# A change to a kernel

A Trainium2 kernel in raw Bass for eight cores. Each change is traced through the code before it is run; then its result is given, and at the end why.

## The inputs

From the reference program:

~~~python
D_MODEL = 2048
BATCH = 8
SEQ = 2048
DEPTH = 1
SSM_WIDTH = D_MODEL // 2
SSM_GROUP = 16
SSM_GROUPS = SSM_WIDTH // SSM_GROUP
SSM_STATE = 64
DT_MIN = 1e-3
DT_MAX = 1e-1
CONV_WIDTH = D_MODEL // 2
CONV_K = 3
D_FF = 5504
EPS = 1e-6
IN_COLS = SSM_WIDTH + 3 * CONV_WIDTH + 2 * D_MODEL
kernel_name = "hybrid_s5_shortconv_macaron_block"
def setup_inputs(seed: int = 0) -> dict:
    key = jax.random.key(seed)
    ks = jax.random.split(key, 32)
    f32 = jnp.float32
    D, F, W, CW, G, N, C = D_MODEL, D_FF, SSM_WIDTH, CONV_WIDTH, SSM_GROUPS, SSM_STATE, SSM_GROUP
    def nrm(k, shape, scale):
        return jax.random.normal(k, shape, f32) * scale
    def gain(k, n):
        return 1.0 + 0.02 * jax.random.normal(k, (n,), f32)
    return {
        "x": jax.random.normal(ks[0], (BATCH, SEQ, D), f32),
        "ffn1_norm": gain(ks[1], D),
        "ffn1_w_gate": nrm(ks[2], (D, F), D ** -0.5),
        "ffn1_w_up": nrm(ks[3], (D, F), D ** -0.5),
        "ffn1_w_down": nrm(ks[4], (F, D), F ** -0.5),
        "mix_norm": gain(ks[5], D),
        "w_in": nrm(ks[6], (D, IN_COLS), D ** -0.5),
        "ssm_lambda_re": -0.5 + 0.01 * jax.random.normal(ks[7], (G, N), f32),
        "ssm_lambda_im": math.pi * jnp.broadcast_to(jnp.arange(N, dtype=f32), (G, N))
                         + 0.01 * jax.random.normal(ks[8], (G, N), f32),
        "ssm_log_dt": jax.random.uniform(ks[9], (G,), f32, math.log(DT_MIN), math.log(DT_MAX)),
        "ssm_b_re": nrm(ks[10], (G, N, C), (2 * C) ** -0.5),
        "ssm_b_im": nrm(ks[11], (G, N, C), (2 * C) ** -0.5),
        "ssm_c_re": nrm(ks[12], (G, C, N), N ** -0.5),
        "ssm_c_im": nrm(ks[13], (G, C, N), N ** -0.5),
        "ssm_d": nrm(ks[14], (W,), 1.0),
        "ssm_w_glu": nrm(ks[15], (W, W), W ** -0.5),
        "ssm_b_glu": nrm(ks[16], (W,), 0.01),
        "ssm_w_out": nrm(ks[17], (W, D), W ** -0.5),
        "conv_w": nrm(ks[18], (CONV_K, CW), CONV_K ** -0.5),
        "conv_b": nrm(ks[19], (CW,), 0.01),
        "conv_w_out": nrm(ks[20], (CW, D), CW ** -0.5),
        "w_o": nrm(ks[21], (D, D), D ** -0.5),
        "ffn2_norm": gain(ks[22], D),
        "ffn2_w_gate": nrm(ks[23], (D, F), D ** -0.5),
        "ffn2_w_up": nrm(ks[24], (D, F), D ** -0.5),
        "ffn2_w_down": nrm(ks[25], (F, D), F ** -0.5),
        "final_norm": gain(ks[26], D),
    }
~~~

## The kernel

This version passes the check below. Parts that the changes do not touch are left out, as marked.

~~~python
import numpy as np
import concourse.bass as bass
import concourse.mybir as mybir
from concourse.bass_utils import run_bass_kernel_spmd
F32 = mybir.dt.float32
BF16 = mybir.dt.bfloat16
AF = mybir.ActivationFunctionType
ALU = mybir.AluOpType
D = 2048
S = 2048
FF = 5504
NF = FF // 128
CH = 1024
NCH = S // CH
NT = CH // 128
L = 8
NM = CH // L
W = 1024
G = 64
TWO_PI = float(2 * np.pi)
MAGIC = 12582912.0
class T:
# ... lines 23 to 33 left out
    def __init__(self, off, size, tiles):
        self.off = off
        self.size = size
        self.tiles = tiles
        self.dead = False
class Prog:
    ENG = ("pe", "act", "dve", "pool", "sp")
    EPOCH = 30000
# ... lines 42 to 49 left out
    def newsem(self, name):
        h = self.nc.alloc_semaphore(name=name)
        self.sems.append(h)
        return len(self.sems) - 1
    def _engev(self, e):
        if self.esem[e] is None or self.ecnt[e] >= self.EPOCH:
            self.esem[e] = self.newsem(f"s_{e}_{len(self.sems)}")
            self.ecnt[e] = 0
        self.ecnt[e] += 1
        return (self.esem[e], self.ecnt[e])
    def _waits(self, eng, reads, writes):
        evs = {}
        for t in reads:
# ... lines 63 to 74 left out
        for s, v in evs.items():
# ... lines 76 to 79 left out
            seen[s] = v
            waits.append((s, v))
        return waits
    def _commit(self, ev, reads, writes):
# ... lines 84 to 87 left out
        for t in reads:
            if t.r.get(s, 0) < v:
                t.r[s] = v
    def op(self, eng, fn, reads=(), writes=()):
        waits = self._waits(eng, reads, writes)
        ev = self._engev(eng)
        self.q[eng].append((waits, fn, (ev[0], 1)))
        self._commit(ev, reads, writes)
        return ev
    def dma(self, eng, fn, reads=(), writes=(), sem_tile=None):
        waits = self._waits(eng, reads, writes)
        st = sem_tile if sem_tile is not None else (writes[0] if writes else reads[0])
        if st.name not in self.dsems:
            self.dsems[st.name] = [self.newsem(f"d_{st.name}"), 0]
        rec = self.dsems[st.name]
        rec[1] += 16
        ev = (rec[0], rec[1])
        self.q[eng].append((waits, fn, (rec[0], 16)))
        self._commit(ev, reads, writes)
        return ev
    def wait_all(self, eng, evs):
        waits = []
        seen = self.seen[eng]
        for s, v in evs:
            if seen.get(s, 0) >= v:
                continue
            seen[s] = v
            waits.append((s, v))
        self.q[eng].append((waits, None, None))
    def emit(self):
        sems = self.sems
        with self.nc.Block() as block:
            def mk(e):
                def body(eng):
                    for waits, fn, inc in self.q[e]:
                        for s, v in waits:
                            eng.wait_ge(sems[s], v)
                        if fn is not None:
                            ins = fn(eng)
# ... lines 127 to 134 left out
C_G1, C_GM, C_G2, C_CW, C_CB, C_SD, C_BG, C_SC2PI = 0, 16, 32, 48, 72, 80, 88, 96
WT = 2048
NB = 16
SWB = 4 * 192 + 4 * 128 + 4 * 256
TBM = NM + 1
def build():
    nc = bass.Bass("TRN2", target_bir_lowering=False)
    P = Prog(nc)
    def din(name, shape, dt=F32):
        return nc.dram_tensor(name, list(shape), dt, kind="ExternalInput").ap()
    def dscr(name, shape, dt):
        return nc.dram_tensor(name, list(shape), dt, kind="Internal").ap()
# ... lines 147 to 163 left out
    iota_d = din("iota", [128, TBM])
    out = nc.dram_tensor("out", [S, D], F32, kind="ExternalOutput").ap()
# ... lines 166 to 171 left out
    x_t = x.rearrange("(c m j) d -> c j m d", c=NCH, j=L)
    out_t = out.rearrange("(c m j) d -> c j m d", c=NCH, j=L)
    Thd = [[T(None, f"hd{i}_{j}") for j in range(4)] for i in range(2 * NT)]
    T_I = [T(None, f"swI{q}") for q in range(8)]
    T_O = [T(None, f"swO{q}") for q in range(8)]
    T_Tp = T(None, "swT")
    T_TAB = [T(None, f"tabd{b}") for b in range(NB)]
# ... lines 179 to 181 left out
    SBB = (nc.sbuf_base + 63) // 64 * 64
    SBE = nc.sbuf_usable_end
    fence = nc.sbuf_tensor("fence", [128, SBE - SBB - 64], mybir.dt.uint8).__enter__()
    handles = {}
    regions = []
    def alloc(name, shape, dt, off, subs=1):
        n = 1
        for s_ in shape[1:]:
            n *= s_
        nbytes = n * (2 if dt == BF16 else 4)
        assert off % 32 == 0 and SBB + off + nbytes <= SBE, (name, off, nbytes)
        key = (name, off, tuple(shape), dt)
        if key not in handles:
            nm = name.rstrip("0123456789_")
            handles[key] = nc.alloc_sbuf_tensor_at(nm, list(shape), dt, offset=SBB + off)
        h = handles[key]
        deps = {}
        keep = []
        for r in regions:
            if r.off < off + nbytes and off < r.off + r.size:
                r.dead = True
                for o in r.tiles:
                    if o.w is not None and deps.get(o.w[0], 0) < o.w[1]:
                        deps[o.w[0]] = o.w[1]
                    for s_, v in o.r.items():
                        if deps.get(s_, 0) < v:
                            deps[s_] = v
                if r.off >= off and r.off + r.size <= off + nbytes:
                    continue
            keep.append(r)
        tiles = [T(h, name if subs == 1 else f"{name}.{i}") for i in range(subs)]
        for t in tiles:
            t.r = dict(deps)
        reg = Region(off, nbytes, tiles)
        for t in tiles:
            t.reg = reg
        keep.append(reg)
        regions[:] = keep
        return tiles[0] if subs == 1 else (h, tiles)
    pb = []
    for i in range(8):
        t = nc.psum_tensor(f"pb{i}", [128, 512], F32).__enter__()
        pb.append(T(t, f"pb{i}"))
    NSLOT = 7
    O_UT = [0, 32768]
    O_RING = 65536
    O_C = O_RING + NSLOT * 4096
    O_VEC, O_IDB, O_CST, O_STAT, O_SM, O_ZC = O_C, O_C + 512, O_C + 768, O_C + 832, O_C + 1088, O_C + 1088 + 7 * 256
    O_A = O_ZC + 64
    assert O_A % 32 == 0
    O_ACT = O_A
    O_SG = O_A + NF * 2048
    O_XQ = O_SG + 4096
    O_HROW = O_XQ + 4096
    O_RES = [O_HROW + 8192 + 2048 * i for i in range(4)] + [O_HROW + 2048 * i for i in range(4)]
    ring = [alloc(f"ring{i}", [128, WT], BF16, O_RING + 4096 * i) for i in range(NSLOT)]
    vec = alloc("vecs", [128, 128], F32, O_VEC)
    identb = alloc("identb", [128, 128], BF16, O_IDB)
    cst = alloc("cst", [128, 4], F32, O_CST)
    stat_h, Tstat = alloc("stat", [128, 64], F32, O_STAT, subs=4)
    sm_h, Tsm = alloc("small", [128, 7, G], F32, O_SM, subs=7)
    I_R, I_INIT, I_LAST, I_COSL, I_SINL, I_T6, I_T7 = range(7)
    zc_h, Tzc = alloc("zcar", [128, 8, 2], F32, O_ZC, subs=8)
    def smv(i):
        return sm_h[:, i, :]
    def col(c):
        return vec.ap[:, c:c + 1]
    class WS:
        def __init__(self):
            self.loads = []
            self.issued = 0
            self.cur = 0
            self.rel = 0
        def add(self, src, n=WT):
            self.loads.append((src, n))
        def pump(self):
            while self.issued < len(self.loads) and self.issued < self.rel + NSLOT:
                src, n = self.loads[self.issued]
                t = ring[self.issued % NSLOT]
                P.dma("pool", lambda e, t=t, src=src, n=n: e.dma_start(out=t.ap[:, 0:n], in_=src, max_dma_last_dim=8192), writes=[t])
                self.issued += 1
        def get(self):
            self.pump()
            t = ring[self.cur % NSLOT]
            assert self.cur < self.issued
            self.cur += 1
            return t
        def done(self, n=1):
            self.rel += n
            self.pump()
    ws = WS()
    DCH = [(k, min(4, NF - k)) for k in range(0, NF, 4)]
# ... lines 274 to 303 left out
    side = []
    def tick(n=1):
        for _ in range(n):
            for g in list(side):
                try:
                    next(g)
                except StopIteration:
                    side.remove(g)
    def drain_side():
        while side:
            tick()
    class Rot:
        def __init__(self, banks):
            self.banks = banks
            self.k = 0
        def next(self):
            b = pb[self.banks[self.k % len(self.banks)]]
            self.k += 1
            return b
    uT = [None, None]
    def new_uT(c):
        uT[c] = alloc(f"uT{c}", [128, 16, CH], BF16, O_UT[c], subs=NT)
    def rstd_ops(k, col0=0):
        st = Tstat[k]
        b = 16 * k
        P.op("act", lambda e: e.activation(out=stat_h[:, b + 1:b + 2], in_=stat_h[:, b:b + 1], func=AF.Sqrt, scale=1.0 / D, bias=cst.ap[:, 0:1]),
             reads=[st, cst], writes=[st])
        P.op("dve", lambda e: e.reciprocal(out=stat_h[:, b + 2:b + 3], in_=stat_h[:, b + 1:b + 2]), reads=[st], writes=[st])
        return stat_h[:, b + 2:b + 3]
    ncnt = [0]
    def hsrc(c, i, src, c0=0, cw=D):
        if src == "x":
            return x_t[c, i][:, c0:c0 + cw], []
        r0 = (c * NT + i) * 128
        return h_d[r0:r0 + 128, c0:c0 + cw], Thd[c * NT + i][c0 // 512:(c0 + cw) // 512]
    def norm_gen(c, src, gcol0, gap=2, first=False):
        new_uT(c)
        uh, ut = uT[c]
        for i in range(NT):
            if first and i % 2:
                hr = alloc("hrowb", [128, D], F32, O_HROW + 8192)
            else:
                hr = alloc("hrow", [128, D], F32, O_HROW)
            ap, rd = hsrc(c, i, src)
            P.dma("sp", lambda e, hr=hr, ap=ap: e.dma_start(out=hr.ap[:], in_=ap), reads=rd, writes=[hr])
            for _ in range(gap):
                yield
            xq = alloc("xqb" if first and i % 2 else "xq", [128, D], BF16, O_SG if first and i % 2 else O_XQ)
            k = ncnt[0] % 4
            ncnt[0] += 1
            st = Tstat[k]
            if first and i % 2 == 0:
                P.op("dve", lambda e, hr=hr, xq=xq, k=k: e.scalar_tensor_tensor(out=xq.ap[:], in0=hr.ap[:], scalar=1.0, in1=hr.ap[:], op0=ALU.mult, op1=ALU.mult,
                                                                               accum_out=stat_h[:, 16 * k:16 * k + 1]),
                     reads=[hr], writes=[xq, st])
            else:
                P.op("act", lambda e, hr=hr, xq=xq, k=k: e.activation(out=xq.ap[:], in_=hr.ap[:], func=AF.Square, accum_out=stat_h[:, 16 * k:16 * k + 1]),
                     reads=[hr], writes=[xq, st])
            rs = rstd_ops(k)
            P.op("act", lambda e, hr=hr, xq=xq, rs=rs: e.activation(out=xq.ap[:], in_=hr.ap[:], func=AF.Copy, scale=rs), reads=[hr, st], writes=[xq])
            for _ in range(gap):
                yield
            for half in range(2):
                bank = pb[6 + half]
                pv = bank.ap[:].bitcast(BF16)
                for q in range(8):
                    kc = half * 8 + q
                    P.op("pe", lambda e, pv=pv, q=q, kc=kc, xq=xq: e.transpose(pv[:, q * 128:(q + 1) * 128], xq.ap[:, kc * 128:(kc + 1) * 128], identb.ap[:]),
                         reads=[xq, identb], writes=[bank])
                g0 = gcol0 + half * 8
                P.op("dve", lambda e, pv=pv, half=half, i=i, g0=g0: e.tensor_tensor(
                        out=uh[:, half * 8:(half + 1) * 8, i * 128:(i + 1) * 128],
                        in0=pv.rearrange("p (k m) -> p k m", k=8),
                        in1=vec.ap[:, g0:g0 + 8].unsqueeze(2).broadcast_to([128, 8, 128]), op=ALU.mult),
                     reads=[bank, vec], writes=[ut[i]])
            if gap:
                yield
    def mm_group(bank, wt, wofs, rhs, n, rd):
        for kc in range(n):
            P.op("pe", lambda e, kc=kc: e.matmul(bank.ap[:], wt.ap[:, wofs + kc * 128:wofs + (kc + 1) * 128], rhs(kc), start=(kc == 0), stop=(kc == n - 1)),
                 reads=[wt] + rd(kc), writes=[bank])
    def u_rhs(c, h):
        uh, ut = uT[c]
        return (lambda kc: uh[:, kc, h * 512:(h + 1) * 512]), (lambda kc: ut[4 * h:4 * h + 4])
    out_evs = []
    def down(c, nf, chunks, lhs, res_src, scale, final=False):
        hfin = []
        if final:
            gf = alloc("gfin", [128, D], F32, O_SG)
            P.dma("sp", lambda e: e.dma_start(out=gf.ap[:], in_=gfin_d), writes=[gf])
            for i in range(NT):
                hfin.append(alloc(f"hfin{i}", [128, D], F32, 8192 * i))
            stf_h, Tstf = alloc("statf", [128, 64], F32, O_STAT, subs=NT)
        for j in range(4):
            res = []
            for i in range(NT):
                t = alloc(f"res{i}", [128, 512], F32, O_RES[i])
                ap, rd = hsrc(c, i, res_src, j * 512, 512)
                P.dma("sp", lambda e, t=t, ap=ap: e.dma_start(out=t.ap[:], in_=ap), reads=rd, writes=[t])
                res.append(t)
            for ck, (f0, n) in enumerate(chunks):
                wt = ws.get()
                for i in range(NT):
                    for q in range(n):
                        f = f0 + q
                        la, lt = lhs(f)
                        P.op("pe", lambda e, i=i, q=q, la=la, f=f, wt=wt: e.matmul(pb[i].ap[:], la[:, i * 128:(i + 1) * 128], wt.ap[:, q * 512:(q + 1) * 512],
                                                                               start=(f == 0), stop=(f == nf - 1)),
                             reads=lt + [wt], writes=[pb[i]])
                    if ck == len(chunks) - 1:
                        t = res[i]
                        if final:
                            hf = hfin[i]
                            dst = hf.ap[:, j * 512:(j + 1) * 512]
                            P.op("dve", lambda e, i=i, t=t, dst=dst: e.scalar_tensor_tensor(out=dst, in0=pb[i].ap[:], scalar=scale, in1=t.ap[:], op0=ALU.mult, op1=ALU.add),
                                 reads=[pb[i], t], writes=[hf])
                            P.op("act", lambda e, dst=dst, t=t, i=i, j=j: e.activation(out=t.ap[:], in_=dst, func=AF.Square, accum_out=stf_h[:, 8 * i + j:8 * i + j + 1]),
                                 reads=[hf], writes=[t, Tstf[i]])
                            if j == 3:
                                b = 8 * i
                                st = Tstf[i]
                                P.op("dve", lambda e, b=b: e.reduce_sum(out=stf_h[:, b + 4:b + 5], in_=stf_h[:, b:b + 4], axis=mybir.AxisListType.X), reads=[st], writes=[st])
                                P.op("act", lambda e, b=b: e.activation(out=stf_h[:, b + 5:b + 6], in_=stf_h[:, b + 4:b + 5], func=AF.Sqrt, scale=1.0 / D, bias=cst.ap[:, 0:1]),
                                     reads=[st, cst], writes=[st])
                                P.op("dve", lambda e, b=b: e.reciprocal(out=stf_h[:, b + 6:b + 7], in_=stf_h[:, b + 5:b + 6]), reads=[st], writes=[st])
                                rs = stf_h[:, b + 6:b + 7]
                                P.op("dve", lambda e, hf=hf, rs=rs: e.scalar_tensor_tensor(out=hf.ap[:], in0=hf.ap[:], scalar=rs, in1=gf.ap[:], op0=ALU.mult, op1=ALU.mult),
                                     reads=[hf, st, gf], writes=[hf])
                                ev = P.dma("sp", lambda e, hf=hf, i=i: e.dma_start(out=out_t[c, i], in_=hf.ap[:]), reads=[hf], sem_tile=hf)
                                out_evs.append(ev)
                        else:
                            P.op("dve", lambda e, i=i, t=t: e.scalar_tensor_tensor(out=t.ap[:], in0=pb[i].ap[:], scalar=scale, in1=t.ap[:], op0=ALU.mult, op1=ALU.add),
                                 reads=[pb[i], t], writes=[t])
                            r0 = (c * NT + i) * 128
                            P.dma("sp", lambda e, t=t, r0=r0, j=j: e.dma_start(out=h_d[r0:r0 + 128, j * 512:(j + 1) * 512], in_=t.ap[:]),
                                  reads=[t], writes=[Thd[c * NT + i][j]], sem_tile=t)
                ws.done()
    def ffn(c, res_src, lead=0, final=False):
        sg = None
        rot = Rot([0, 1, 2, 3])
        act = [None] * NF
        cnt = 0
        seq = [(f, h) for h in range(2) for f in range(lead)] + [(f, h) for f in range(lead, NF) for h in range(2)]
        slots = {}
        left = {}
        for (f, h) in seq:
            if f not in slots:
                slots[f] = (ws.get(), ws.get())
                left[f] = 2
                act[f] = alloc(f"act{f}", [128, CH], BF16, O_ACT + 2048 * f, subs=2)
            rhs, rd = u_rhs(c, h)
            bg, bu = rot.next(), rot.next()
            mm_group(bg, slots[f][0], 0, rhs, 16, rd)
            tick()
            mm_group(bu, slots[f][1], 0, rhs, 16, rd)
            if sg is None and (lead == 0 or f >= lead):
                sg = [alloc(f"sg{i}", [128, 512], F32, O_SG + 2048 * i) for i in range(2)]
            if sg is not None:
                s_ = sg[cnt % 2]
            else:
                s_ = alloc(f"sgx{cnt % 2}", [128, 512], F32, O_ACT + 2048 * (NF - 4 + cnt % 2))
            P.op("act", lambda e, s_=s_, bg=bg: e.activation(out=s_.ap[:], in_=bg.ap[:], func=AF.Silu), reads=[bg], writes=[s_])
            ah, at = act[f]
            P.op("dve", lambda e, s_=s_, bu=bu, ah=ah, h=h: e.tensor_tensor(out=ah[:, h * 512:(h + 1) * 512], in0=bu.ap[:], in1=s_.ap[:], op=ALU.mult),
                 reads=[bu, s_], writes=[at[h]])
            cnt += 1
            left[f] -= 1
            if left[f] == 0:
                ws.done(2)
            tick()
        drain_side()
        down(c, NF, DCH, lambda f: (act[f][0], act[f][1]), res_src, 0.5, final=final)
    def mixer(c):
        o = O_A
        ya_h, Tya = alloc("ya", [128, 8, CH], BF16, o, subs=16)
        yb_h, Tyb = alloc("yb", [128, 8, CH], BF16, o + 16384, subs=16)
        o += 32768
        O_M2 = o
        def bufs(name, shape, dt, n):
            nonlocal o
            sz = 1
            for s_ in shape[1:]:
                sz *= s_
            sz = (sz * (2 if dt == BF16 else 4) + 31) // 32 * 32
# ... lines 488 to 495 left out
        SW = bufs("SW", [128, SWB], BF16, 2)
        TB = bufs("TB", [128, 2, 4, TBM], F32, 2)
        a1 = bufs("a1_", [128, 4, NM], F32, 2)
        a2 = bufs("a2_", [128, 4, NM], F32, 1)
        Z = bufs("Z", [128, 4, TBM], F32, 2)
# ... lines 501 to 528 left out
                        P.dma("sp", lambda e, tb=tb, r0=r0: e.dma_start(out=vb_d[r0:r0 + 128, :], in_=tb.ap[:]), reads=[tb], writes=[T_vb[cb]], sem_tile=tb)
                        P.dma("sp", lambda e, t=t, r0=r0: e.dma_start(out=v_d[r0:r0 + 128, :], in_=t.ap[:]), reads=[t], writes=[T_v[cb]], sem_tile=t)
# ... lines 531 to 611 left out
            P.dma("sp", lambda e: e.dma_start(out=dst, in_=ys.ap[:]), reads=[ys], writes=[T_y[b]], sem_tile=ys)
        def eld(cb):
            r0 = cb * 128
            P.dma("sp", lambda e: e.dma_start(out=v32.ap[:], in_=v_d[r0:r0 + 128, :]), reads=[T_v[cb]], writes=[v32])
            P.dma("sp", lambda e: e.dma_start(out=yre.ap[:], in_=y_d[r0:r0 + 128, :]), reads=[T_y[2 * cb], T_y[2 * cb + 1]], writes=[yre])
# ... lines 617 to 625 left out
        def at(u, fn):
            todo.setdefault(u, []).append(fn)
# ... lines 628 to 654 left out
        def gate(wt, h, q):
            bk = rot2.next()
            rhs, rd = u_rhs(c, h)
            mm_group(bk, wt, 0, rhs, 16, rd)
            t = sab[q][h]
            P.op("act", lambda e: e.activation(out=t.ap[:], in_=bk.ap[:], func=AF.Sigmoid), reads=[bk], writes=[t])
            tick()
# ... lines 662 to 668 left out
        def merge(i, h):
            mh, mt = mg[i]
            sa, sb_ = sab[0][h], sab[1][h]
            P.op("dve", lambda e: e.tensor_tensor(out=mh[:, h * 512:(h + 1) * 512], in0=sa.ap[:], in1=sb_.ap[:], op=ALU.add), reads=[sa, sb_], writes=[mt[h]])
# ... lines 673 to 714 left out
        down(c, 16, [(k, 4) for k in range(0, 16, 4)], lambda f: (mg[f][0], mg[f][1]), "h", 1.0)
    def final_gen(c):
        gf = alloc("gfin", [128, D], F32, O_UT[0])
        P.dma("sp", lambda e: e.dma_start(out=gf.ap[:], in_=gfin_d), writes=[gf])
        for i in range(NT):
# ... lines 720 to 728 left out
            P.op("act", lambda e, hr=hr, xq=xq, k=k: e.activation(out=xq.ap[:], in_=hr.ap[:], func=AF.Square, accum_out=stat_h[:, 16 * k:16 * k + 1]),
                 reads=[hr], writes=[xq, st])
            rs = rstd_ops(k)
            yield
            P.op("dve", lambda e, hr=hr, rs=rs: e.scalar_tensor_tensor(out=hr.ap[:], in0=hr.ap[:], scalar=rs, in1=gf.ap[:], op0=ALU.mult, op1=ALU.mult),
                 reads=[hr, st, gf], writes=[hr])
            ev = P.dma("sp", lambda e, hr=hr, i=i: e.dma_start(out=out_t[c, i], in_=hr.ap[:]), reads=[hr], sem_tile=hr)
            out_evs.append(ev)
            yield
            yield
    def setup_gen():
        O_S = O_UT[1]
        O_H = O_ACT + 26 * 2048
        ho = [O_H]
        def hb(name, shape):
            n = 4
            for s_ in shape[1:]:
                n *= s_
            t = alloc(name, shape, F32, ho[0])
            ho[0] += (n + 31) // 32 * 32
            assert ho[0] <= O_ACT + (NF - 4) * 2048
            return t
        def dve(fn, rd, wr):
            P.op("dve", fn, reads=rd, writes=wr)
        def tt(o, a, b, op, rd, wr):
            P.op("dve", lambda e: e.tensor_tensor(out=o, in0=a, in1=b, op=op), reads=rd, writes=wr)
        def ts(o, a, s1, s2, op0, op1, rd, wr):
            P.op("dve", lambda e: e.tensor_scalar(out=o, in0=a, scalar1=s1, scalar2=s2, op0=op0, op1=op1), reads=rd, writes=wr)
        lam = hb("lam_s", [128, 3, G])
        iota = hb("iota_s", [128, TBM])
        P.dma("sp", lambda e: e.dma_start(out=lam.ap[:], in_=lam_d), writes=[lam])
        P.dma("sp", lambda e: e.dma_start(out=iota.ap[:], in_=iota_d), writes=[iota])
        dve(lambda e: e.memset(smv(I_INIT), 0.0), [], [Tsm[I_INIT]])
        yield
        dt = hb("dt_s", [128, G])
        ld_ = hb("ld_s", [128, G])
        th = hb("th_s", [128, G])
        ph = hb("ph_s", [128, G])
        t0 = hb("t0_s", [128, G])
        t1 = hb("t1_s", [128, G])
        t2 = hb("t2_s", [128, G])
        fre = hb("fre_s", [128, G])
        fim = hb("fim_s", [128, G])
        E9 = hb("E9", [128, 9, G])
        q9 = hb("q9", [128, 2, 9, G])
        P9 = hb("P9", [128, 2, 9, G])
        lre, lim, ldt = lam.ap[:, 0, :], lam.ap[:, 1, :], lam.ap[:, 2, :]
        P.op("act", lambda e: e.activation(out=dt.ap[:], in_=ldt, func=AF.Exp), reads=[lam], writes=[dt])
        ts(lre, lre, -1e-4, None, ALU.min, ALU.bypass, [lam], [lam])
        tt(ld_.ap[:], lre, dt.ap[:], ALU.mult, [lam, dt], [ld_])
        dve(lambda e: e.scalar_tensor_tensor(out=th.ap[:], in0=lim, scalar=1.0 / TWO_PI, in1=dt.ap[:], op0=ALU.mult, op1=ALU.mult), [lam, dt], [th])
        tt(E9.ap[:], ld_.ap[:].unsqueeze(1).broadcast_to([128, 9, G]), iota.ap[:, 0:9].unsqueeze(2).broadcast_to([128, 9, G]), ALU.mult, [ld_, iota], [E9])
        P.op("act", lambda e: e.activation(out=E9.ap[:], in_=E9.ap[:], func=AF.Exp), reads=[E9], writes=[E9])
        P.op("act", lambda e: e.activation(out=smv(I_R), in_=E9.ap[:, 8, :], func=AF.Copy), reads=[E9], writes=[Tsm[I_R]])
        tt(q9.ap[:, 1], th.ap[:].unsqueeze(1).broadcast_to([128, 9, G]), iota.ap[:, 0:9].unsqueeze(2).broadcast_to([128, 9, G]), ALU.mult, [th, iota], [q9])
        ts(q9.ap[:, 0], q9.ap[:, 1], 0.25, None, ALU.add, ALU.bypass, [q9], [q9])
        q9f = q9.ap[:].rearrange("p a b c -> p (a b c)")
# ... lines 786 to 795 left out
        for (dst, add) in ((I_COSL, 0.25), (I_SINL, 0.0)):
# ... lines 797 to 804 left out
        dve(lambda e: e.reciprocal(out=t0.ap[:], in_=t0.ap[:]), [t0], [t0])
        ts(t1.ap[:], are, -1.0, None, ALU.add, ALU.bypass, [P9], [t1])
        tt(fre.ap[:], t1.ap[:], lre, ALU.mult, [t1, lam], [fre])
        tt(t2.ap[:], aim, lim, ALU.mult, [P9, lam], [t2])
        tt(fre.ap[:], fre.ap[:], t2.ap[:], ALU.add, [fre, t2], [fre])
        tt(fre.ap[:], fre.ap[:], t0.ap[:], ALU.mult, [fre, t0], [fre])
        tt(fim.ap[:], aim, lre, ALU.mult, [P9, lam], [fim])
        tt(t2.ap[:], t1.ap[:], lim, ALU.mult, [t1, lam], [t2])
        tt(fim.ap[:], fim.ap[:], t2.ap[:], ALU.subtract, [fim, t2], [fim])
        tt(fim.ap[:], fim.ap[:], t0.ap[:], ALU.mult, [fim, t0], [fim])
        yield
        Q9 = hb("Q9", [128, 4, 9, G])
        fb = [t.ap[:].unsqueeze(1).broadcast_to([128, 9, G]) for t in (fre, fim)]
        tt(Q9.ap[:, 0], P9.ap[:, 0], fb[0], ALU.mult, [P9, fre], [Q9])
        tt(Q9.ap[:, 2], P9.ap[:, 1], fb[1], ALU.mult, [P9, fim], [Q9])
        tt(Q9.ap[:, 0], Q9.ap[:, 0], Q9.ap[:, 2], ALU.subtract, [Q9], [Q9])
        tt(Q9.ap[:, 1], P9.ap[:, 0], fb[1], ALU.mult, [P9, fim], [Q9])
        tt(Q9.ap[:, 2], P9.ap[:, 1], fb[0], ALU.mult, [P9, fre], [Q9])
        tt(Q9.ap[:, 1], Q9.ap[:, 1], Q9.ap[:, 2], ALU.add, [Q9], [Q9])
        ts(Q9.ap[:, 2:4], Q9.ap[:, 0:2], -1.0, None, ALU.mult, ALU.bypass, [Q9], [Q9])
        yield
        lo, hi = slice(0, 64), slice(64, 128)
        so = [O_S]
        def sb_(name, shape, dt_=F32):
            n = 4 if dt_ == F32 else 2
            for s_ in shape[1:]:
                n *= s_
            t = alloc(name, shape, dt_, so[0])
            so[0] += (n + 31) // 32 * 32
            assert so[0] <= O_S + 32768, name
            return t
        def cp(dst, src, rd, wr):
            P.op("dve", lambda e: e.tensor_copy(out=dst, in_=src), reads=rd, writes=wr)
        CK = sb_("CK", [128, G, 16])
# ... lines 839 to 856 left out
        Osb = sb_("Osb", [128, 4, 2, 16, 8], BF16)
        tmp2 = sb_("stmp2", [128, 4, 16, 8])
        for b in range(NB):
            gs = slice(4 * b, 4 * b + 4)
            for v in range(2):
                def cf(k):
                    return coef[k].ap[:, 1:9, gs].rearrange("p e g -> p g e").unsqueeze(2).broadcast_to([128, 4, 16, 8])
                def cc(k):
                    return Ct.ap[:, gs, k, :].unsqueeze(3).broadcast_to([128, 4, 16, 8])
                tt(tmp1.ap[:], cc(0), cf(2 * v), ALU.mult, [Ct, coef[2 * v]], [tmp1])
                tt(tmp2.ap[:], cc(1), cf(2 * v + 1), ALU.mult, [Ct, coef[2 * v + 1]], [tmp2])
                tt(Osb.ap[:, :, v], tmp1.ap[:], tmp2.ap[:], ALU.add, [tmp1, tmp2], [Osb])
            P.dma("sp", lambda e, b=b: e.dma_start(out=SW_d[:, b, 1280:2304], in_=Osb.ap[:].rearrange("p g v c j -> p (g v c j)")),
                  reads=[Osb], writes=[T_O[b // 2]], sem_tile=Osb)
            yield
        so[0] = base1
        Bt = sb_("Bt_s", [128, G, 2, 16])
        idf = sb_("ident_f", [128, 128])
        aP = sb_("aP", [128, 8, G])
        bP = sb_("bP", [128, 8, G])
        P.dma("sp", lambda e: e.dma_start(out=Bt.ap[:], in_=Bt_d), writes=[Bt])
        P.dma("sp", lambda e: e.dma_start(out=idf.ap[:], in_=ident_d), writes=[idf])
        cp(aP.ap[lo], P9.ap[lo, 0, 0:8], [P9], [aP])
        cp(aP.ap[hi], P9.ap[hi, 1, 0:8], [P9], [aP])
        ts(bP.ap[lo], P9.ap[lo, 1, 0:8], -1.0, None, ALU.mult, ALU.bypass, [P9], [bP])
        cp(bP.ap[hi], P9.ap[hi, 0, 0:8], [P9], [bP])
        yield
        yield
        Bp = sb_("Bp", [128, 4, 16, 8])
        bt2 = sb_("bt2", [128, 4, 16, 8])
        Isb = sb_("Isb", [128, 4, 192], BF16)
        for b in range(NB):
            gs = slice(4 * b, 4 * b + 4)
            def pf(t):
                return t.ap[:, ::-1, gs].rearrange("p e g -> p g e").unsqueeze(2).broadcast_to([128, 4, 16, 8])
            def bc(k):
                return Bt.ap[:, gs, k, :].unsqueeze(3).broadcast_to([128, 4, 16, 8])
            tt(Bp.ap[:], bc(0), pf(aP), ALU.mult, [Bt, aP], [Bp])
            tt(bt2.ap[:], bc(1), pf(bP), ALU.mult, [Bt, bP], [bt2])
            tt(Bp.ap[:], Bp.ap[:], bt2.ap[:], ALU.add, [Bp, bt2], [Bp])
            yield
            for g in range(4):
                bg = Bp.ap[:, g].rearrange("p c j -> p (c j)")
                P.op("pe", lambda e, g=g, bg=bg: e.transpose(pb[4].ap[:, g * 128:(g + 1) * 128], bg, idf.ap[:]), reads=[Bp, idf], writes=[pb[4]])
            for g in range(4):
                bg = Bp.ap[:, g].rearrange("p c j -> p (c j)")
                P.op("pe", lambda e, g=g, bg=bg, b=b: e.matmul(pb[5].ap[:, g * 16:(g + 1) * 16], bg, CK.ap[:, 4 * b + g, :], start=True, stop=True), reads=[Bp, CK], writes=[pb[5]])
            pv = pb[4].ap[:].rearrange("p (g s) -> p g s", g=4)
            P.op("act", lambda e, pv=pv: e.activation(out=Isb.ap[:, :, 0:128], in_=pv, func=AF.Copy), reads=[pb[4]], writes=[Isb])
            P.op("act", lambda e, pv=pv: e.activation(out=Isb.ap[:, :, 128:192], in_=pv[:, :, 0:64], func=AF.Copy), reads=[pb[4]], writes=[Isb])
            P.op("act", lambda e, b=b: e.activation(out=Kraw.ap[:, 4 * b:4 * b + 4, :], in_=pb[5].ap[:, 0:64].rearrange("p (g c) -> p g c", g=4), func=AF.Copy), reads=[pb[5]], writes=[Kraw])
            P.dma("sp", lambda e, b=b: e.dma_start(out=SW_d[:, b, 0:768], in_=Isb.ap[:].rearrange("p g s -> p (g s)")),
                  reads=[Isb], writes=[T_I[b // 2]], sem_tile=Isb)
            yield
        so[0] = base1
        shf = sb_("shf", [128, L, 128])
        Tsb = sb_("Tsb", [128, G, 16, 8], BF16)
        shb = sb_("shb", [128, L, 128], BF16)
        P.dma("sp", lambda e: e.dma_start(out=shf.ap[:], in_=shift_d), writes=[shf])
        yield
        cp(shb.ap[:], shf.ap[:], [shf], [shb])
        yield
        for j in range(L):
            for hf in range(2):
                bk = pb[4 + hf]
                gs = slice(32 * hf, 32 * hf + 32)
                P.op("pe", lambda e, j=j, bk=bk, gs=gs: e.matmul(bk.ap[:], shb.ap[:, j, :], Kraw.ap[:, gs, :].rearrange("p g c -> p (g c)"), start=True, stop=True),
                     reads=[shb, Kraw], writes=[bk])
                P.op("act", lambda e, j=j, bk=bk, gs=gs: e.activation(out=Tsb.ap[:, gs, :, j], in_=bk.ap[:].rearrange("p (g c) -> p g c", g=32), func=AF.Copy),
                     reads=[bk], writes=[Tsb])
            yield
        P.dma("sp", lambda e: e.dma_start(out=SW_d[:, :, 768:1280], in_=Tsb.ap[:].rearrange("p (b g) c j -> p b (g c j)", b=NB)), reads=[Tsb], writes=[T_Tp], sem_tile=Tsb)
        so[0] = O_S
        tq = [sb_(f"tq{k}", [128, 2, 4, TBM]) for k in range(2)]
        tr = sb_("tr", [128, 2, 4, TBM])
        trf = tr.ap[:].rearrange("p a g m -> p (a g m)")
        for b in range(NB):
            q_ = tq[b % 2]
            qf = q_.ap[:].rearrange("p a g m -> p (a g m)")
            gs = slice(4 * b, 4 * b + 4)
            tt(q_.ap[:, 1], iota.ap[:].unsqueeze(1).broadcast_to([128, 4, TBM]), ph.ap[:, gs].unsqueeze(2).broadcast_to([128, 4, TBM]), ALU.mult, [iota, ph], [q_])
            ts(q_.ap[:, 0], q_.ap[:, 1], 0.25, None, ALU.add, ALU.bypass, [q_], [q_])
            ts(trf, qf, MAGIC, MAGIC, ALU.add, ALU.subtract, [q_], [tr])
            tt(qf, qf, trf, ALU.subtract, [q_, tr], [q_])
            P.op("act", lambda e, q_=q_: e.activation(out=q_.ap[:, 0], in_=q_.ap[:, 0], func=AF.Sin, scale=TWO_PI), reads=[q_], writes=[q_])
            P.op("act", lambda e, q_=q_: e.activation(out=q_.ap[:, 1], in_=q_.ap[:, 1], func=AF.Sin, scale=col(C_SC2PI)), reads=[q_, vec], writes=[q_])
            P.dma("sp", lambda e, q_=q_, b=b: e.dma_start(out=TAB_d[:, b], in_=q_.ap[:]), reads=[q_], writes=[T_TAB[b]], sem_tile=q_)
            yield
    def seq(*gens):
        for g in gens:
            for _ in g():
                yield
    idf0 = alloc("idf0", [128, 128], F32, O_HROW + 8192 + 7168 - 512)
    P.dma("sp", lambda e: e.dma_start(out=idf0.ap[:], in_=ident_d), writes=[idf0])
    P.dma("sp", lambda e: e.dma_start(out=vec.ap[:], in_=vec_d), writes=[vec])
    P.op("act", lambda e: e.activation(out=identb.ap[:], in_=idf0.ap[:], func=AF.Copy), reads=[idf0], writes=[identb])
    P.op("dve", lambda e: e.memset(cst.ap[:, 0:1], 1e-6), writes=[cst])
    ws.pump()
    for _ in norm_gen(0, "x", C_G1, gap=0, first=True):
        pass
    side.append(seq(lambda: setup_gen(), lambda: norm_gen(1, "x", C_G1)))
    ffn(0, "x", lead=3)
    side.append(norm_gen(0, "h", C_GM))
    ffn(1, "x")
    new_m = norm_gen(1, "h", C_GM)
    side.append(new_m)
    mixer(0)
    side.append(norm_gen(0, "h", C_G2))
    mixer(1)
    side.append(norm_gen(1, "h", C_G2))
    ffn(0, "h")
    side.append(final_gen(0))
    ffn(1, "h", final=True)
# ... lines 970 to 974 left out
    def cols(v, n):
        return np.ascontiguousarray(np.asarray(v, f32).reshape(n, 128).T)
    def tilesA(w, m=128):
        k, n = w.shape
        return np.ascontiguousarray(w.reshape(k // 128, 128, n // m, m).transpose(2, 1, 0, 3).reshape(n // m, 128, (k // 128) * m))
    vec = np.zeros((128, 128), f32)
# ... lines 981 to 1036 left out
        vec=vec, gfin=gfin, lam=lam, Bt=Bt, Ct=Ct, ident=np.eye(128, dtype=f32), perm=perm, shift=shift,
        iota=np.ascontiguousarray(np.broadcast_to(np.arange(TBM, dtype=f32), (128, TBM))),
# ... lines 1039 to 1045 left out
_NC_CACHE = {}
# ... lines 1047 to 1059 left out
def kernel(**inputs):
    return run(inputs, 8).astype(np.float32)
~~~

## The check

Each version is built for the chip and then run in the instruction-level simulator with its race detector on. The run must end, and the outputs must be finite and agree with the reference within bounds. A version can fail by a data race, a semaphore race, a deadlock, NaN or inf, wrong values, a read of memory that it has not written, or a refusal by the build. The simulator fills memory that was never written with NaN and refuses most reads of bytes that still belong to an earlier tile.

## Change 1, to the kernel above

~~~diff
--- before.py
+++ after.py
@@ -229,6 +229,7 @@
     O_VEC, O_IDB, O_CST, O_STAT, O_SM, O_ZC = O_C, O_C + 512, O_C + 768, O_C + 832, O_C + 1088, O_C + 1088 + 7 * 256
     O_A = O_ZC + 64
     assert O_A % 32 == 0
+    O_KEEP = O_A + NF * 2048 + 4096 + 4096 + 16384
     O_ACT = O_A
     O_SG = O_A + NF * 2048
     O_XQ = O_SG + 4096
@@ -336,48 +337,89 @@
             return x_t[c, i][:, c0:c0 + cw], []
         r0 = (c * NT + i) * 128
         return h_d[r0:r0 + 128, c0:c0 + cw], Thd[c * NT + i][c0 // 512:(c0 + cw) // 512]
-    def norm_gen(c, src, gcol0, gap=2, first=False):
+    def sqsum(eng, hr, xq, k):
+        st = Tstat[k]
+        if eng == "dve":
+            P.op("dve", lambda e: e.scalar_tensor_tensor(out=xq.ap[:], in0=hr.ap[:], scalar=1.0, in1=hr.ap[:], op0=ALU.mult, op1=ALU.mult,
+                                                         accum_out=stat_h[:, 16 * k:16 * k + 1]),
+                 reads=[hr], writes=[xq, st])
+        else:
+            P.op("act", lambda e: e.activation(out=xq.ap[:], in_=hr.ap[:], func=AF.Square, accum_out=stat_h[:, 16 * k:16 * k + 1]),
+                 reads=[hr], writes=[xq, st])
+    def scale_rows(hr, xq, k):
+        rs = rstd_ops(k)
+        P.op("act", lambda e: e.activation(out=xq.ap[:], in_=hr.ap[:], func=AF.Copy, scale=rs), reads=[hr, Tstat[k]], writes=[xq])
+    def to_uT(c, i, xq, gcol0, half):
+        uh, ut = uT[c]
+        bank = pb[6 + half]
+        pv = bank.ap[:].bitcast(BF16)
+        for q in range(8):
+            kc = half * 8 + q
+            P.op("pe", lambda e, q=q, kc=kc: e.transpose(pv[:, q * 128:(q + 1) * 128], xq.ap[:, kc * 128:(kc + 1) * 128], identb.ap[:]),
+                 reads=[xq, identb], writes=[bank])
+        g0 = gcol0 + half * 8
+        P.op("dve", lambda e: e.tensor_tensor(out=uh[:, half * 8:(half + 1) * 8, i * 128:(i + 1) * 128],
+                                              in0=pv.rearrange("p (k m) -> p k m", k=8),
+                                              in1=vec.ap[:, g0:g0 + 8].unsqueeze(2).broadcast_to([128, 8, 128]), op=ALU.mult),
+             reads=[bank, vec], writes=[ut[i]])
+    def next_stat():
+        ncnt[0] += 1
+        return (ncnt[0] - 1) % 4
+    def norm_gen(c, src, gcol0, gap=2):
         new_uT(c)
-        uh, ut = uT[c]
         for i in range(NT):
-            if first and i % 2:
-                hr = alloc("hrowb", [128, D], F32, O_HROW + 8192)
-            else:
-                hr = alloc("hrow", [128, D], F32, O_HROW)
+            hr = alloc("hrow", [128, D], F32, O_HROW)
             ap, rd = hsrc(c, i, src)
             P.dma("sp", lambda e, hr=hr, ap=ap: e.dma_start(out=hr.ap[:], in_=ap), reads=rd, writes=[hr])
             for _ in range(gap):
                 yield
-            xq = alloc("xqb" if first and i % 2 else "xq", [128, D], BF16, O_SG if first and i % 2 else O_XQ)
-            k = ncnt[0] % 4
-            ncnt[0] += 1
-            st = Tstat[k]
-            if first and i % 2 == 0:
-                P.op("dve", lambda e, hr=hr, xq=xq, k=k: e.scalar_tensor_tensor(out=xq.ap[:], in0=hr.ap[:], scalar=1.0, in1=hr.ap[:], op0=ALU.mult, op1=ALU.mult,
-                                                                               accum_out=stat_h[:, 16 * k:16 * k + 1]),
-                     reads=[hr], writes=[xq, st])
-            else:
-                P.op("act", lambda e, hr=hr, xq=xq, k=k: e.activation(out=xq.ap[:], in_=hr.ap[:], func=AF.Square, accum_out=stat_h[:, 16 * k:16 * k + 1]),
-                     reads=[hr], writes=[xq, st])
-            rs = rstd_ops(k)
-            P.op("act", lambda e, hr=hr, xq=xq, rs=rs: e.activation(out=xq.ap[:], in_=hr.ap[:], func=AF.Copy, scale=rs), reads=[hr, st], writes=[xq])
+            xq = alloc("xq", [128, D], BF16, O_XQ)
+            k = next_stat()
+            sqsum("act", hr, xq, k)
+            scale_rows(hr, xq, k)
             for _ in range(gap):
                 yield
-            for half in range(2):
-                bank = pb[6 + half]
-                pv = bank.ap[:].bitcast(BF16)
-                for q in range(8):
-                    kc = half * 8 + q
-                    P.op("pe", lambda e, pv=pv, q=q, kc=kc, xq=xq: e.transpose(pv[:, q * 128:(q + 1) * 128], xq.ap[:, kc * 128:(kc + 1) * 128], identb.ap[:]),
-                         reads=[xq, identb], writes=[bank])
-                g0 = gcol0 + half * 8
-                P.op("dve", lambda e, pv=pv, half=half, i=i, g0=g0: e.tensor_tensor(
-                        out=uh[:, half * 8:(half + 1) * 8, i * 128:(i + 1) * 128],
-                        in0=pv.rearrange("p (k m) -> p k m", k=8),
-                        in1=vec.ap[:, g0:g0 + 8].unsqueeze(2).broadcast_to([128, 8, 128]), op=ALU.mult),
-                     reads=[bank, vec], writes=[ut[i]])
-            if gap:
-                yield
+            to_uT(c, i, xq, gcol0, 0)
+            to_uT(c, i, xq, gcol0, 1)
+            yield
+    first_st = {}
+    def first_sq(i):
+        hr = first_st["hx"][i]
+        xq = alloc("xqb" if i % 2 else "xq", [128, D], BF16, O_SG if i % 2 else O_XQ)
+        k = next_stat()
+        sqsum("act" if i % 2 else "dve", hr, xq, k)
+        scale_rows(hr, xq, k)
+        first_st[i] = xq
+    def first_tr(i):
+        to_uT(0, i, first_st[i], C_G1, 0)
+        to_uT(0, i, first_st[i], C_G1, 1)
+    def first_half():
+        new_uT(0)
+        offs = [O_HROW, O_HROW + 8192] + [O_UT[1] + 8192 * q for q in range(4)] + [O_ACT + 8192 * (2 + q) for q in range(2)]
+        first_st["hx"] = [alloc(f"hx{i}", [128, D], F32, offs[i]) for i in range(NT)]
+        for i, hr in enumerate(first_st["hx"]):
+            P.dma("sp", lambda e, hr=hr, i=i: e.dma_start(out=hr.ap[:], in_=x_t[0, i]), writes=[hr])
+        first_sq(0)
+        first_sq(1)
+        for i in range(4):
+            first_tr(i)
+            if i < 2:
+                first_sq(i + 2)
+    def rest_gen():
+        yield
+        first_sq(4)
+        yield
+        first_sq(5)
+        yield
+        first_tr(4)
+        first_sq(6)
+        yield
+        first_tr(5)
+        first_sq(7)
+        yield
+        first_tr(6)
+        yield
+        first_tr(7)
     def mm_group(bank, wt, wofs, rhs, n, rd):
         for kc in range(n):
             P.op("pe", lambda e, kc=kc: e.matmul(bank.ap[:], wt.ap[:, wofs + kc * 128:wofs + (kc + 1) * 128], rhs(kc), start=(kc == 0), stop=(kc == n - 1)),
@@ -386,7 +428,7 @@
         uh, ut = uT[c]
         return (lambda kc: uh[:, kc, h * 512:(h + 1) * 512]), (lambda kc: ut[4 * h:4 * h + 4])
     out_evs = []
-    def down(c, nf, chunks, lhs, res_src, scale, final=False):
+    def down(c, nf, chunks, lhs, res_src, scale, final=False, extra=None):
         hfin = []
         if final:
             gf = alloc("gfin", [128, D], F32, O_SG)
@@ -402,6 +444,8 @@
                 P.dma("sp", lambda e, t=t, ap=ap: e.dma_start(out=t.ap[:], in_=ap), reads=rd, writes=[t])
                 res.append(t)
             for ck, (f0, n) in enumerate(chunks):
+                if extra is not None and 1 <= ck <= 8:
+                    next(extra, None)
                 wt = ws.get()
                 for i in range(NT):
                     for q in range(n):
@@ -438,7 +482,7 @@
                             P.dma("sp", lambda e, t=t, r0=r0, j=j: e.dma_start(out=h_d[r0:r0 + 128, j * 512:(j + 1) * 512], in_=t.ap[:]),
                                   reads=[t], writes=[Thd[c * NT + i][j]], sem_tile=t)
                 ws.done()
-    def ffn(c, res_src, lead=0, final=False):
+    def ffn(c, res_src, lead=0, final=False, extra=None):
         sg = None
         rot = Rot([0, 1, 2, 3])
         act = [None] * NF
@@ -472,7 +516,7 @@
                 ws.done(2)
             tick()
         drain_side()
-        down(c, NF, DCH, lambda f: (act[f][0], act[f][1]), res_src, 0.5, final=final)
+        down(c, NF, DCH, lambda f: (act[f][0], act[f][1]), res_src, 0.5, final=final, extra=extra)
     def mixer(c):
         o = O_A
         ya_h, Tya = alloc("ya", [128, 8, CH], BF16, o, subs=16)
@@ -738,15 +782,15 @@
             yield
     def setup_gen():
         O_S = O_UT[1]
-        O_H = O_ACT + 26 * 2048
-        ho = [O_H]
-        def hb(name, shape):
+        ho = [O_HROW, O_ACT + 28 * 2048]
+        hend = [O_KEEP, O_ACT + (NF - 4) * 2048]
+        def hb(name, shape, w=0):
             n = 4
             for s_ in shape[1:]:
                 n *= s_
-            t = alloc(name, shape, F32, ho[0])
-            ho[0] += (n + 31) // 32 * 32
-            assert ho[0] <= O_ACT + (NF - 4) * 2048
+            t = alloc(name, shape, F32, ho[w])
+            ho[w] += (n + 31) // 32 * 32
+            assert ho[w] <= hend[w]
             return t
         def dve(fn, rd, wr):
             P.op("dve", fn, reads=rd, writes=wr)
@@ -755,22 +799,20 @@
         def ts(o, a, s1, s2, op0, op1, rd, wr):
             P.op("dve", lambda e: e.tensor_scalar(out=o, in0=a, scalar1=s1, scalar2=s2, op0=op0, op1=op1), reads=rd, writes=wr)
         lam = hb("lam_s", [128, 3, G])
-        iota = hb("iota_s", [128, TBM])
+        iota, ph = keep["iota"], keep["ph"]
         P.dma("sp", lambda e: e.dma_start(out=lam.ap[:], in_=lam_d), writes=[lam])
-        P.dma("sp", lambda e: e.dma_start(out=iota.ap[:], in_=iota_d), writes=[iota])
         dve(lambda e: e.memset(smv(I_INIT), 0.0), [], [Tsm[I_INIT]])
         yield
         dt = hb("dt_s", [128, G])
         ld_ = hb("ld_s", [128, G])
         th = hb("th_s", [128, G])
-        ph = hb("ph_s", [128, G])
         t0 = hb("t0_s", [128, G])
         t1 = hb("t1_s", [128, G])
         t2 = hb("t2_s", [128, G])
         fre = hb("fre_s", [128, G])
         fim = hb("fim_s", [128, G])
-        E9 = hb("E9", [128, 9, G])
-        q9 = hb("q9", [128, 2, 9, G])
+        E9 = hb("E9", [128, 9, G], 1)
+        q9 = hb("q9", [128, 2, 9, G], 1)
         P9 = hb("P9", [128, 2, 9, G])
         lre, lim, ldt = lam.ap[:, 0, :], lam.ap[:, 1, :], lam.ap[:, 2, :]
         P.op("act", lambda e: e.activation(out=dt.ap[:], in_=ldt, func=AF.Exp), reads=[lam], writes=[dt])
@@ -813,7 +855,7 @@
         tt(fim.ap[:], fim.ap[:], t2.ap[:], ALU.subtract, [fim, t2], [fim])
         tt(fim.ap[:], fim.ap[:], t0.ap[:], ALU.mult, [fim, t0], [fim])
         yield
-        Q9 = hb("Q9", [128, 4, 9, G])
+        Q9 = hb("Q9", [128, 4, 9, G], 1)
         fb = [t.ap[:].unsqueeze(1).broadcast_to([128, 9, G]) for t in (fre, fim)]
         tt(Q9.ap[:, 0], P9.ap[:, 0], fb[0], ALU.mult, [P9, fre], [Q9])
         tt(Q9.ap[:, 2], P9.ap[:, 1], fb[1], ALU.mult, [P9, fim], [Q9])
@@ -865,6 +907,8 @@
                     return Ct.ap[:, gs, k, :].unsqueeze(3).broadcast_to([128, 4, 16, 8])
                 tt(tmp1.ap[:], cc(0), cf(2 * v), ALU.mult, [Ct, coef[2 * v]], [tmp1])
                 tt(tmp2.ap[:], cc(1), cf(2 * v + 1), ALU.mult, [Ct, coef[2 * v + 1]], [tmp2])
+                if v == 0:
+                    yield
                 tt(Osb.ap[:, :, v], tmp1.ap[:], tmp2.ap[:], ALU.add, [tmp1, tmp2], [Osb])
             P.dma("sp", lambda e, b=b: e.dma_start(out=SW_d[:, b, 1280:2304], in_=Osb.ap[:].rearrange("p g v c j -> p (g v c j)")),
                   reads=[Osb], writes=[T_O[b // 2]], sem_tile=Osb)
@@ -882,11 +926,12 @@
         cp(bP.ap[hi], P9.ap[hi, 0, 0:8], [P9], [bP])
         yield
         yield
-        Bp = sb_("Bp", [128, 4, 16, 8])
+        Bps = [sb_(f"Bp{k}", [128, 4, 16, 8]) for k in range(2)]
         bt2 = sb_("bt2", [128, 4, 16, 8])
         Isb = sb_("Isb", [128, 4, 192], BF16)
-        for b in range(NB):
+        def bp_ops(b):
             gs = slice(4 * b, 4 * b + 4)
+            Bp = Bps[b % 2]
             def pf(t):
                 return t.ap[:, ::-1, gs].rearrange("p e g -> p g e").unsqueeze(2).broadcast_to([128, 4, 16, 8])
             def bc(k):
@@ -894,7 +939,8 @@
             tt(Bp.ap[:], bc(0), pf(aP), ALU.mult, [Bt, aP], [Bp])
             tt(bt2.ap[:], bc(1), pf(bP), ALU.mult, [Bt, bP], [bt2])
             tt(Bp.ap[:], Bp.ap[:], bt2.ap[:], ALU.add, [Bp, bt2], [Bp])
-            yield
+        def ik_ops(b):
+            Bp = Bps[b % 2]
             for g in range(4):
                 bg = Bp.ap[:, g].rearrange("p c j -> p (c j)")
                 P.op("pe", lambda e, g=g, bg=bg: e.transpose(pb[4].ap[:, g * 128:(g + 1) * 128], bg, idf.ap[:]), reads=[Bp, idf], writes=[pb[4]])
@@ -907,6 +953,13 @@
             P.op("act", lambda e, b=b: e.activation(out=Kraw.ap[:, 4 * b:4 * b + 4, :], in_=pb[5].ap[:, 0:64].rearrange("p (g c) -> p g c", g=4), func=AF.Copy), reads=[pb[5]], writes=[Kraw])
             P.dma("sp", lambda e, b=b: e.dma_start(out=SW_d[:, b, 0:768], in_=Isb.ap[:].rearrange("p g s -> p (g s)")),
                   reads=[Isb], writes=[T_I[b // 2]], sem_tile=Isb)
+        bp_ops(0)
+        yield
+        for b in range(NB):
+            if b + 1 < NB:
+                bp_ops(b + 1)
+            yield
+            ik_ops(b)
             yield
         so[0] = base1
         shf = sb_("shf", [128, L, 128])
@@ -926,18 +979,25 @@
                      reads=[bk], writes=[Tsb])
             yield
         P.dma("sp", lambda e: e.dma_start(out=SW_d[:, :, 768:1280], in_=Tsb.ap[:].rearrange("p (b g) c j -> p b (g c j)", b=NB)), reads=[Tsb], writes=[T_Tp], sem_tile=Tsb)
-        so[0] = O_S
-        tq = [sb_(f"tq{k}", [128, 2, 4, TBM]) for k in range(2)]
-        tr = sb_("tr", [128, 2, 4, TBM])
+    def setup_tables():
+        iota, ph = keep["iota"], keep["ph"]
+        ot = O_UT[0]
+        tq = []
+        for k in range(2):
+            tq.append(alloc(f"tq{k}", [128, 2, 4, TBM], F32, ot))
+            ot += 4160
+        tr = alloc("tr", [128, 2, 4, TBM], F32, ot)
         trf = tr.ap[:].rearrange("p a g m -> p (a g m)")
         for b in range(NB):
             q_ = tq[b % 2]
             qf = q_.ap[:].rearrange("p a g m -> p (a g m)")
             gs = slice(4 * b, 4 * b + 4)
-            tt(q_.ap[:, 1], iota.ap[:].unsqueeze(1).broadcast_to([128, 4, TBM]), ph.ap[:, gs].unsqueeze(2).broadcast_to([128, 4, TBM]), ALU.mult, [iota, ph], [q_])
-            ts(q_.ap[:, 0], q_.ap[:, 1], 0.25, None, ALU.add, ALU.bypass, [q_], [q_])
-            ts(trf, qf, MAGIC, MAGIC, ALU.add, ALU.subtract, [q_], [tr])
-            tt(qf, qf, trf, ALU.subtract, [q_, tr], [q_])
+            P.op("dve", lambda e, q_=q_, gs=gs: e.tensor_tensor(out=q_.ap[:, 1], in0=iota.ap[:].unsqueeze(1).broadcast_to([128, 4, TBM]),
+                                                               in1=ph.ap[:, gs].unsqueeze(2).broadcast_to([128, 4, TBM]), op=ALU.mult), reads=[iota, ph], writes=[q_])
+            P.op("dve", lambda e, q_=q_: e.tensor_scalar(out=q_.ap[:, 0], in0=q_.ap[:, 1], scalar1=0.25, scalar2=None, op0=ALU.add, op1=ALU.bypass), reads=[q_], writes=[q_])
+            yield
+            P.op("dve", lambda e, qf=qf: e.tensor_scalar(out=trf, in0=qf, scalar1=MAGIC, scalar2=MAGIC, op0=ALU.add, op1=ALU.subtract), reads=[q_], writes=[tr])
+            P.op("dve", lambda e, qf=qf: e.tensor_tensor(out=qf, in0=qf, in1=trf, op=ALU.subtract), reads=[q_, tr], writes=[q_])
             P.op("act", lambda e, q_=q_: e.activation(out=q_.ap[:, 0], in_=q_.ap[:, 0], func=AF.Sin, scale=TWO_PI), reads=[q_], writes=[q_])
             P.op("act", lambda e, q_=q_: e.activation(out=q_.ap[:, 1], in_=q_.ap[:, 1], func=AF.Sin, scale=col(C_SC2PI)), reads=[q_, vec], writes=[q_])
             P.dma("sp", lambda e, q_=q_, b=b: e.dma_start(out=TAB_d[:, b], in_=q_.ap[:]), reads=[q_], writes=[T_TAB[b]], sem_tile=q_)
@@ -946,16 +1006,20 @@
         for g in gens:
             for _ in g():
                 yield
-    idf0 = alloc("idf0", [128, 128], F32, O_HROW + 8192 + 7168 - 512)
+    keep = {}
+    keep["iota"] = alloc("iota_s", [128, TBM], F32, O_KEEP)
+    keep["ph"] = alloc("ph_s", [128, G], F32, O_KEEP + 544)
+    idf0 = alloc("idf0", [128, 128], F32, O_KEEP + 800)
     P.dma("sp", lambda e: e.dma_start(out=idf0.ap[:], in_=ident_d), writes=[idf0])
     P.dma("sp", lambda e: e.dma_start(out=vec.ap[:], in_=vec_d), writes=[vec])
     P.op("act", lambda e: e.activation(out=identb.ap[:], in_=idf0.ap[:], func=AF.Copy), reads=[idf0], writes=[identb])
     P.op("dve", lambda e: e.memset(cst.ap[:, 0:1], 1e-6), writes=[cst])
     ws.pump()
-    for _ in norm_gen(0, "x", C_G1, gap=0, first=True):
-        pass
-    side.append(seq(lambda: setup_gen(), lambda: norm_gen(1, "x", C_G1)))
-    ffn(0, "x", lead=3)
+    first_half()
+    P.dma("sp", lambda e: e.dma_start(out=keep["iota"].ap[:], in_=iota_d), writes=[keep["iota"]])
+    tabs = setup_tables()
+    side.append(seq(rest_gen, setup_gen, lambda: norm_gen(1, "x", C_G1)))
+    ffn(0, "x", lead=3, extra=tabs)
     side.append(norm_gen(0, "h", C_GM))
     ffn(1, "x")
     new_m = norm_gen(1, "h", C_GM)
~~~

### Trace

1. The hunks, in order.
- `O_KEEP = O_A + NF * 2048 + 4096 + 4096 + 16384` is new.
- `norm_gen` loses `first` and is split into `sqsum`, `scale_rows`, `to_uT` and `next_stat`. It still uses hrow, xq and banks 6/7.
- `first_half` and `rest_gen` are new. They use eight `hx` tiles, xq/xqb at O_XQ/O_SG, uT0 and banks 6/7.
- `down` and `ffn` get `extra`, advanced for `1 <= ck <= 8`.
- `setup_gen`: `hb` gets two areas, iota and ph come from `keep`, the output loop has one more yield, and Bp becomes two buffers with `bp_ops`/`ik_ops`.
- The tables move to `setup_tables`, in O_UT[0].
- The main sequence allocates `keep`, runs `first_half()`, loads iota, and puts `rest_gen` ahead of `setup_gen` on `side`.

2. Space. O_C = 65536 + 7*4096 = 94208. O_ZC = 94208 + 1088 + 1792 = 97088, so O_A = 97152. O_SG = 97152 + 88064 = 185216, O_XQ = 189312 and O_HROW = 193408. O_KEEP = 209792, equal to O_HROW + 16384. The last new tile is idf0, ending at 209792 + 800 + 512 = 211104. The Trainium skill's SBUF page gives about 208 KiB usable, 212992 bytes, leaving 1888 bytes less SBB. `nc.sbuf_base` is not printed, so the margin is positive on printed numbers but small.

3. Do the `hx` tiles collide with anything live? hx0/hx1 fill O_HROW..O_KEEP. hx2..5 fill O_UT[1]. hx6/7 sit at O_ACT + 16384 and + 24576, that is act8..act15. The lead items allocate act0..2 and sgx at `O_ACT + 2048 * (NF - 4 + cnt % 2)`, slots 39 and 40. Among these `ffn` tiles there is no overlap before act8, which comes at f = 8.

4. The xq rotation. xq holds even i, xqb odd i. In `first_half`: sq0, sq1, tr0, sq2, tr1, sq3, tr2, tr3. In `rest_gen`: sq4, sq5, tr4, sq6, tr5, sq7, tr6, tr7. Each transpose of tile i is recorded before sq(i+2) allocates over its buffer, and `alloc` copies the old reads and writes into `t.r = dict(deps)`. The rotation holds. The new helpers' lambdas capture per-call arguments, so no late binding arises.

5. Which columns of uT0 exist when `ffn(0, "x", lead=3, extra=tabs)` starts? `first_half` ends with tr0..tr3, writing `ut[0]`..`ut[3]`, columns 0..511. `ut[4]`..`ut[7]` depend on ticks. `u_rhs` for h = 1 reads columns 512..1023 and lists `ut[4 * h:4 * h + 4]`, tiles 4 to 7.

6. The ticks of `rest_gen`, by hand. `seq` does `for _ in g(): yield`, so one `next` runs to one yield:
- tick 1: the bare leading `yield`, nothing recorded.
- tick 2: sq4.
- tick 3: sq5.
- tick 4: tr4, sq6.
- tick 5: tr5, sq7.
- tick 6: tr6.
- tick 7: tr7, then straight on into `setup_gen`.

7. The items of `ffn`. With lead = 3, `seq` is (0,0), (1,0), (2,0), (0,1), (1,1), (2,1), then f from 3. Each item does `mm_group(bg, ...)`, `tick()`, `mm_group(bu, ...)`, ops, `tick()`. Item 1 takes ticks 1 and 2, item 2 takes 3 and 4, item 3 takes 5 and 6. Item 4 is (0,1), and its `mm_group(bg, slots[f][0], 0, rhs, 16, rd)` is recorded before tick 7.

8. So is `ut[7]` written before item 4's gate group reads it? Only tr0..tr6 have been recorded by then. The sole write of columns 896..1023 is `to_uT(0, 7, ...)` in tick 7, after that group. On the PE queue even the transposes of tile 7 stand behind these 16 matmuls. The tile's dictionary holds nothing that would make the matmul wait for a later writer. The later DVE write does see the matmul's read as a dependency, so the pair is ordered read first, then write; that rules out a race and a cycle here.

9. Could those bytes hold something already? uT0 lies at O_UT[0] = 0. Before this point allocations lie at O_UT[1], the ring, the constants, O_ACT, O_SG, O_XQ, O_HROW and O_KEEP. The tq tiles also use O_UT[0], but `setup_tables` is first advanced in `down`. Nothing has written uT0 columns 896..1023, so 16 matmuls with N = 512 stream 128 unwritten columns each. The read is on every schedule. The old code finished all eight tiles in a plain loop before `ffn`.

10. The remaining parts. `setup_gen` at O_HROW: lam 768, eight [128, G] tiles 2048 and P9 4608 give 7424 of 16384 bytes. The second area runs from slot 28 to slot 39, 22528 bytes, for E9 2304, q9 4608 and Q9 9216. Setup starts in tick 7, after sq7 has consumed the last hx tile.

11. Bp pair: the area after base1 takes Bt 8192, idf 512, aP and bP 4096, two Bp 4096, bt2 2048 and Isb 1536, 20480 bytes. The existing shf, Tsb, shb set takes 4096 + 16384 + 2048 = 22528 from the same base, so the extra Bp fits. `bp_ops(b + 1)` writes the other buffer than `ik_ops(b)` reads.

12. Tables: DCH has 11 chunks, so `1 <= ck <= 8` gives 8 calls for each of 4 values of j, 32 in all. `setup_tables` yields twice per block, 32, and the 32nd call records block 15's DMA before its second yield. The tq/tr tiles end at 12448, inside the 32 KiB of the dead uT0. iota is loaded before `ffn`; the write of ph lies in left-out lines of `setup_gen`, which `drain_side()` finishes before `down`.

13. Weighing. The one certain fault is one tick too few: item 4's gate matmuls read uT0's tile 7 before its first write. It comes very early, ahead of anything in `down` or the mixer. NaN in bank 3 or the next bank of the rotation would be its consequence (item 4 takes banks 2 and 3 for its two groups, so the gate lands in bank 2). The cause is a read of memory never written, so the forecast is that failure, with the NaN outcome second.

Verdict before the run: it reads memory that it has not written, or goes out of bounds (chance of passing: 3 in 100).

### Result

The version read memory that it had not written, or went out of bounds.

~~~text
RuntimeError: Attempt to read data for sbuf tensor uT_59 (id: 23) accessed memory that's partially uninitialized
~~~

## Trying a fix

Step 8 found it: `uT_59` in the message is uT0, "partially uninitialized" because columns 896..1023 await `to_uT(0, 7, ...)` in tick 7, while item 4 reads them after six ticks. `rest_gen` must finish in six, so its leading `yield` has to go.

~~~diff
--- before.py
+++ after.py
@@ -407,5 +407,4 @@
                 first_sq(i + 2)
     def rest_gen():
-        yield
         first_sq(4)
         yield
~~~

The ticks now record sq4; sq5; tr4 and sq6; tr5 and sq7; tr6; tr7. The sixth falls at the end of item 3, so `ut[7]` is written before item 4 lists it, and each buffer of the xq pair is still transposed before its reuse. Setup starts one tick earlier, after the last hx tile was read. A second fault in the left-out setup lines or the tight space stays possible, but the printed counts and totals hold, so a pass is likely. Chance of passing: 87 in 100.

The patched version passed the check.

The run confirms that, with the leading `yield` gone, tile 7 of uT0 is written before item 4, and it raised no second fault; the patched version was not run on a chip. The patch cures the fault and keeps the split between `first_half` and `rest_gen`. It gives up only the idle tick, so setup starts one tick earlier. One extra `tick()` before item 4 in `ffn` would be another place by the count, not tested.

## Why change 1 failed

The rule comes from the code: the dependency lists are built in recording order, so a read waits only for writes already recorded. Before the change, the plain loop over `norm_gen(0, ...)` had recorded all eight tiles of uT0 before `ffn` began.

A chip would be harmed too. The f = 0 gate product for those 128 columns would use whatever SBUF held, while the write of tile 7 lands afterwards. That outcome on a chip was not run.

The trace in hindsight. The forecast was right. Steps 6 to 8 decided it. Step 13 is false in "NaN in bank 3 or the next bank of the rotation": items 1 to 4 take banks 0/1, 2/3, 0/1, 2/3, so the gate lands in bank 2, as its own bracket says. Step 2's unprinted `nc.sbuf_base` is settled, since the build went through to the simulator. Step 12 rested on left-out lines for the write of ph; the passing run of the patched version raises no fault there. No second fault was named.

To carry over. When producers move from a finished loop into a generator advanced by consumer ticks, count the tick that records the last producer against the first consumer that reads it, counting a leading bare `yield` as one tick.
